# A change to a kernel

A Trainium2 kernel in raw Bass. Each change is traced through the code before it is run; then its result is given, and at the end why.

## The inputs

From the reference program:

~~~python
D_MODEL = 1024
BATCH = 1
SEQ = 512
DEPTH = 1
DEC_BATCH = 8
DEC_SEQ = 4
PAST_LEN = 2048
PAGE_SIZE = 128
HEAD_DIM = 64
ROT_DIM = HEAD_DIM // 4
ROPE_THETA = 500000.0
EPS = 1e-6
QB = 128
NEG = -1e30
A_HEADS = 8
A_PATTERNS = ((128, 1), (512, 4), (2048, 16))
A_BUF = 2048
B_HEADS = 8
B_KV = 2
B_REP = B_HEADS // B_KV
CMP_LEN = 32
CMP_STRIDE = 16
CMP_HIDDEN = 128
SEL_BLOCK = 64
SEL_TOPK = 16
WIN_B = 512
SEL_QB = 32
MEM_TOKENS = 256
MEM_HEADS = 4
MEM_HEAD_DIM = 128
D_FF = 2816
CONV_W = 3
A_WIDTH = A_HEADS * HEAD_DIM
B_WIDTH = B_HEADS * HEAD_DIM
IN_SIZES = (A_WIDTH, A_WIDTH, A_WIDTH, B_WIDTH, 6 * B_KV * HEAD_DIM, 3 * B_HEADS, 2 * D_MODEL)
IN_TOTAL = sum(IN_SIZES)
kernel_name = 'hybrid_dilated_nsa_memxattn_convffn_step'
~~~

The reference program's inputs, by name, type and shape:

~~~text
x_prompt: float32 [1, 512, 1024]
x_sample: float32 [8, 4, 1024]
cache_a_kv: float32 [1, 8, 2048, 2, 8, 64]
cache_b_kv: float32 [1, 160, 128, 4, 2, 64]
cache_b_win: float32 [1, 8, 512, 2, 2, 64]
cache_mem_kv: float32 [1, 8, 256, 2, 4, 128]
cache_ffn_conv: float32 [1, 8, 2, 5632]
page_table: int32 [8, 16]
mem_prompt: float32 [1, 256, 1024]
g_mix: float32 [1, 1024]
w_in: float32 [1, 1024, 4888]
g_qa: float32 [1, 64]
g_ka: float32 [1, 64]
g_qb: float32 [1, 64]
g_kb: float32 [1, 3, 64]
pe_cmp: float32 [1, 2, 32, 64]
w_cmp1: float32 [1, 2, 2048, 128]
w_cmp2: float32 [1, 2, 128, 64]
w_br_a: float32 [1, 512, 1024]
w_br_b: float32 [1, 512, 1024]
w_o: float32 [1, 1024, 1024]
g_xattn: float32 [1, 1024]
g_mem: float32 [1, 1024]
w_mq: float32 [1, 1024, 512]
w_mkv: float32 [1, 1024, 1024]
g_mq: float32 [1, 128]
g_mk: float32 [1, 128]
w_mo: float32 [1, 512, 1024]
g_ffn: float32 [1, 1024]
w_ffn_up: float32 [1, 1024, 5632]
w_conv: float32 [1, 3, 5632]
b_conv: float32 [1, 5632]
w_ffn_down: float32 [1, 2816, 1024]
~~~

## The kernel

This version passes the check below. Parts that the changes do not touch are left out, as marked.

~~~python
from contextlib import ExitStack
import numpy as np
import concourse.bass as bass
from concourse import mybir
F32 = mybir.dt.float32
I32 = mybir.dt.int32
ALU = mybir.AluOpType
ACT = mybir.ActivationFunctionType
AX_X = mybir.AxisListType.X
ds = bass.ds
P = 128
D = 1024
KD = D // P
T = 512
QT = T // P
NSEQ, S = 8, 4
SN = NSEQ * S
NT = T + SN
HALF = NT // 2
PAST, PAGE = 2048, 128
NPAGE = PAST // PAGE
HD = 64
# ... lines 23 to 28 left out
KF = FF // P
NTILE = 16
QA, KA, QB, KC, KS, KW, VC = 0, 4, 8, 12, 13, 14, 15
# ... lines 32 to 59 left out
def constants():
# ... lines 61 to 76 left out
    rows = np.arange(P)
    seq, qs = rows // 32, rows % 4
# ... lines 79 to 93 left out
    same = (seq[:, None] == seq[None, :]) & (qs[:, None] == qs[None, :]) & ((rows // 16)[:, None] == (rows // 16)[None, :])
# ... lines 95 to 98 left out
    for g in range(2):
        pick[g, 4 * (4 * g + seq) + qs, rows] = 1.0
    c["token_of_row"] = pick.transpose(1, 0, 2).reshape(SN, 2 * P)
    je = (rows % 16 // 4) * 2 + rows % 32 // 16
# ... lines 103 to 109 left out
def lay_out(x_prompt, x_sample, cache_a_kv, cache_b_kv, cache_b_win, cache_mem_kv, cache_ffn_conv, page_table,
# ... lines 111 to 165 left out
    a["pages_v"] = pg[:, :, 3].reshape(n_phys, PAGE, P)
# ... lines 167 to 198 left out
        self.engine, self.sem, self.n, self.offset = engine, sem, 0, None
# ... lines 200 to 224 left out
def project(nc, d, m, sem):
    with ExitStack() as mine:
        def sb(name, shape, dt=F32):
            return mine.enter_context(nc.sbuf_tensor(name, shape, dt))
        ps = m.ps
# ... lines 230 to 258 left out
        with nc.Block() as block:
            @block.sync
            def _(sp):
                for dst, name in ((m.ones, "ones"), (m.g_model, "g_model"), (head_ones, "head_ones"), (rot, "rot"),
                                  (cos, "cos"), (sin, "sin"), (g_heads, "g_heads"), (m.g_memh, "g_memh"),
                                  (m.ident, "ident")):
                    sp.dma_start(dst[:, :], d[name]).then_inc(const_in, 16)
                sp.wait_ge(x_in, 16)
                for j in range(NJOB):
                    if j >= RING:
                        sp.wait_ge(z_full, j - RING + 1)
                    src = d["w_proj"][order[j]] if j < NTILE else d["w_memk"][j - NTILE]
                    sp.dma_start(ring[:, j % RING], src).then_inc(chunk_in[j % RING], 16)
# ... lines 272 to 283 left out
            def _(act):
# ... lines 285 to 296 left out
                def roots(j):
                    c = slice(0, NT if j < NTILE else MTOK)
# ... lines 299 to 328 left out
            def _(pe):
                def sums(j, lhs, src, width, k_tiles):
                    for k in range(k_tiles):
                        if width == NT:
                            for a in range(2):
                                last = pe.matmul(ps[:, 4 + a, 0:HALF], lhs, src(k)[:, a * HALF:(a + 1) * HALF],
                                                 start=(k == 0), stop=(k == k_tiles - 1))
                        else:
                            last = pe.matmul(ps[:, 4, 0:width], lhs, src(k)[:, 0:width],
# ... lines 338 to 385 left out
                for u in range(NVAL):
# ... lines 387 to 394 left out
                    else:
                        n = P if u < QT else SN
                        for cols, out in ((slice(0, 512), wide[0:n]), (slice(512, VCOL), narrow[0:n, 0:VCOL - 512])):
                            for k in range(KD):
                                last = pe.matmul(out, h[:, k, u * P:u * P + n], w_val[:, k, cols],
# ... lines 400 to 402 left out
            def _(dve):
                step = Steps(dve, dve_step)
                def root_of(j, full, cols, divisor):
# ... lines 406 to 409 left out
                    reciprocal_root(dve, None, "dve", mean[:, 0:cols], root[:, 0:cols], scratch[:, 0:cols],
# ... lines 411 to 450 left out
def one(t, index, cols):
    return t[:, ds(index, 1), cols].rearrange("p a n -> p (a n)")
class Compress:
    GELU, CUBE = -2.0 * (2.0 / np.pi) ** 0.5, 0.044715
    def __init__(self, sb, sem, ps, w1, w2, bias, n, banks):
        self.ps, self.w1, self.w2, self.bias, self.n = ps, w1, w2, bias, n
# ... lines 457 to 512 left out
    def act_small(self, act, turn, kv, dst):
        act.wait_ge(self.small_full, turn + 1)
        n = self.n
        src = self.ps[:, self.small, 0:n - 1] if kv == 0 else self.ps[0:n - 1, self.small, P:2 * P]
        act.copy(dst, src).then_inc(self.small_out, 1)
def attend_prompt(nc, d, m, sem):
    with ExitStack() as mine:
        def sb(name, shape, dt=F32):
            return mine.enter_context(nc.sbuf_tensor(name, shape, dt))
        ps = m.ps
# ... lines 523 to 545 left out
        with nc.Block() as block:
            @block.sync
            def _(sp):
                for dst, name in ((w1, "w_cmp1"), (pe_col, "pe_cmp"), (w2, "w_cmp2"), (mask_dil, "mask_dil"),
                                  (mask_causal, "mask_causal"), (mask_cmp, "mask_cmp"), (live, "cmp_live")):
                    full = (slice(None),) * len(dst.shape)
                    sp.dma_start(dst[full], d[name]).then_inc(const_in, 16)
                sp.wait_ge(m.tokens_stored, 16 * 7)
            @block.gpsimd
            def _(pool):
                for dst, src in ((m.zs[:, :, :], m.z[:, :, T:NT]), (m.vas[:, :], m.va[0:SN, QT, :]),
                                 (m.vbs[:, :], m.vb[0:SN, QT, :]), (m.gates[:, :], m.gate[0:SN, QT, :])):
                    pool.tensor_copy(dst, src)
# ... lines 559 to 561 left out
                with pool.Fori(0, 4) as j:
                    for i in range(4):
                        e = i % 2
                        src = one(m.z, j + (QA if i < 2 else QB), slice(0, T))
                        pool.tensor_copy(q_pad[i][e * HD:(e + 1) * HD, :], src[e * HD:(e + 1) * HD, :])\
# ... lines 567 to 569 left out
            def _(act):
# ... lines 571 to 579 left out
                with act.Fori(0, 4) as j:
# ... lines 581 to 598 left out
                    for i in range(2):
                        act.wait_ge(ot_full, j * 2 + (i + 1))
                        act.copy(one(m.oa, j + 4 * i, slice(0, T)), ps[:, 4 + i, :]).then_inc(ot_out, 1)
            @block.tensor
            def _(pe):
# ... lines 604 to 618 left out
                with pe.Fori(0, 4) as j:
                    def scores(u):
# ... lines 621 to 623 left out
                        key = {DIL: lambda n: one(m.z, j + KA, slice(0, n)), SLC: lambda n: m.z[:, KS, 0:n],
# ... lines 625 to 640 left out
                    def values(u):
# ... lines 642 to 649 left out
                        else:
                            for k in range(qt + 1):
                                v = m.va[:, k, ds(j * P + e * HD, HD)] if kind == DIL else \
# ... lines 653 to 671 left out
            def _(dve):
# ... lines 673 to 684 left out
                with dve.Fori(0, 4) as j:
                    PER = 64
                    first, step.offset = step.n, j * PER
                    def finish_unit(u):
# ... lines 689 to 692 left out
                        if kind != DIL:
                            branch = (CMP, SLC, WIN).index(kind)
                            gate = m.gate[:, qt, ds(j * 2 + branch * 8 + e, 1)]
                            if kind == CMP:
                                step.done(dve.tensor_tensor(f, f, live[:, qt:qt + 1], ALU.mult))
                                step.wait()
                            step.done(dve.tensor_tensor(f, f, gate, ALU.mult))
                            step.wait()
                        o = (o_dil if kind == DIL else o_nsa)[:, qt, e * HD:(e + 1) * HD]
                        src = ps[:, 6 + u % 2, 0:HD]
                        dve.wait_ge(o_full, j * U + (u + 1))
                        if kind in (DIL, SLC):
                            dve.tensor_scalar(o, src, f, None, ALU.mult).then_inc(o_out, 1)
                        else:
                            dve.wait_ge(o_out, j * U + (u - 3))
                            dve.scalar_tensor_tensor(out=o, in0=src, scalar=f, in1=o, op0=ALU.mult, op1=ALU.add)\
                                .then_inc(o_out, 1)
                    for u in range(U + 6):
                        if u < U:
                            e, kind, qt = units[u]
                            n = width(u)
                            table = {DIL: mask_dil, SLC: mask_causal, WIN: mask_causal}.get(kind)
                            mask = mask_cmp[:, qt * NCMP_P:(qt + 1) * NCMP_P] if kind == CMP else table[:, T - n:T]
                            dve.wait_ge(s_full, j * U + (u + 1))
                            if u >= 4:
                                dve.wait_ge(pt_full, j * U + (u - 3))
                            dve.sem_inc(begun, 1)
                            dve.tensor_tensor_reduce(score[:, u % 4, 0:n], ps[:, u % 4, 0:n], mask, -SCALE, 3e38,
                                                     ALU.add, ALU.min, low[:, u % 8:u % 8 + 1]).then_inc(s_done, 1)
                        if u >= 6:
                            dve.wait_ge(e_done, j * U + (u - 5))
                            finish_unit(u - 6)
                    dve.wait_ge(ot_full, j * 2 + 2)
                    assert step.n - first == PER
                step.offset = None
def attend_sample(nc, d, m, sem):
    with ExitStack() as mine:
        def sb(name, shape, dt=F32):
            return mine.enter_context(nc.sbuf_tensor(name, shape, dt))
        ps = m.ps
# ... lines 733 to 739 stand in the diff
        s_win, s_cmp = sb("s_win", [P, 512 + SN]), sb("s_cmp", [P, NCMP_S])
        mask_dil, mask_win = sb("mask_sdil_sb", [P, NKEY_A + SN]), sb("mask_swin_sb", [P, 512 + SN])
        mask_new, pick = sb("mask_snew_sb", [P, SN]), sb("pick_sb", [SN, P])
        t_dil, t_slc = sb("t_dil", [P, 8, P]), sb("t_slc", [P, 18, P])
        t_win, t_cmp, t_cmpg = sb("t_win", [P, 5, P]), sb("t_cmp", [P, P]), sb("t_cmpg", [P, P])
        kc, vc = sb("skc", [P, NCMP_S]), sb("svc", [NCMP_S, 4, P])
        overlap, same = sb("overlap_sb", [NCMP_S, NBLK]), sb("same_sb", [P, P])
        forced, earlier = sb("forced_sb", [P, NBLK]), sb("earlier_sb", [P, NBLK * NBLK])
        gate_pick, gates = sb("gate_pick_sb", [P, 24]), sb("gates", [P, 24])
        o_rows = sb("o_rows", [P, 640])
        gate3, importance = sb("gate3", [P, 3]), sb("importance", [P, NBLK])
        points, drop = sb("points", [P, NBLK]), sb("drop", [P, NBLK])
        small = sb("small_s", [P, 16])
        low, total, factor = (lambda i: small[:, i:i + 1]), (lambda i: small[:, 4 + i:5 + i]), \
            (lambda i: small[:, 8 + i:9 + i])
        table = sb("page_table_sb", [1, NSEQ * NPAGE], I32)
        rank = t_slc[:, :, :].rearrange("p a b -> p (a b)")
        beats, ties = (rank[:, i * NBLK * NBLK:(i + 1) * NBLK * NBLK].rearrange("p (j i) -> p j i", i=NBLK)
                       for i in range(2))
# ... lines 759 to 765 stand in the diff
        q_zero, q_ready, k_pass = sem("q_zero"), sem("q_ready"), sem("k_pass")
        tile_full, tile_act, tile_dve = sem("tile_full"), sem("tile_act"), sem("tile_dve")
        new_full, new_out = sem("new_full"), sem("new_out")
        low_ready, exp_ready, prob_ready = sem("low_ready"), sem("sexp_ready"), sem("prob_ready")
        turn_full, turn_out = sem("turn_full"), sem("turn_out")
        imp_full, imp_out, points_full = sem("imp_full"), sem("imp_out"), sem("points_full")
        rows_out, so_full, so_out = sem("rows_out"), sem("so_full"), sem("so_out")
        dve_step, begun = sem("sample_dve_step"), sem("sample_begun")
        cmp = Compress(sb, sem, ps, w1, w2, m.cmp_bias, 128, (0, 6, 1))
        C, A, W, S_ = range(4)
        turns = [(1, s_cmp, [0], t_cmp), (2, s_cmp, [0], t_cmpg), (3, s_dil, [0, 1, 2, 3], t_dil),
                 (3, s_dil, [4, 5, 6, 7], t_dil), (4, s_win, [0, 1, 2, 3], t_win), (4, s_win, [4], t_win)] \
            + [(5, s_slc, list(range(a, min(a + 4, NB + 1))), t_slc) for a in range(0, NB + 1, 4)]
        NTURN = len(turns)
        with nc.Block() as block:
            @block.sync
            def _(sp):
                sp.dma_start(table[:, :], d["page_table"]).then_inc(table_in, 16)
# ... lines 784 to 799 stand in the diff
                                table[0:1, ds(seq * NPAGE + p4 * 4, 4)], engines=(mybir.EngineType.SP,), min_val=0,
                                max_val=d["pages_k"].shape[0] - 1)
                            for c, page in enumerate(at):
                                p = p4 * 4 + c
# ... lines 804 to 810 stand in the diff
                            sp.wait_ge(group_used, g + 1)
                            for dst, name in ((mask_dil, "mask_sdil"), (mask_win, "mask_swin"), (mask_new, "mask_snew")):
                                sp.dma_start(dst[:, :], d[name][ds(g, 1)].rearrange("a p n -> p (a n)"))\
                                    .then_inc(group_in, 16)
                            sp.dma_start(pick[:, :], d["token_of_row"][:, ds(g * P, P)]).then_inc(group_in, 16)
            @block.gpsimd
            def _(pool):
                pool.wait_ge(weights_in, 32)
                for dst, name in ((overlap, "overlap"), (same, "same_query"), (forced, "forced"),
                                  (earlier, "earlier"), (gate_pick, "gate_of_row")):
                    pool.dma_start(dst[:, :], d[name]).then_inc(const_in, 16)
                pool.sem_inc(dil_used, 2)
                pool.memset(q_dil[:, :, :], 0.0).then_inc(q_zero, 1)
                pool.memset(q_nsa[:, :], 0.0).then_inc(q_zero, 1)
                pool.wait_ge(q_zero, 2)
                with pool.Fori(0, 2) as g:
                    for e in range(2):
                        half = slice(e * HD, (e + 1) * HD)
                        for hp in range(4):
                            dst = q_dil[half, hp, :].rearrange("p (i h q) -> p i h q", i=4, q=S)[:, :, 2 * hp + e, :]
                            src = m.zs[half, QA + hp, ds(g * 16, 16)].rearrange("p (i q) -> p i q", q=S)
                            pool.tensor_copy(dst, src).then_inc(q_ready, 1)
                        for r in range(4):
                            dst = q_nsa[half, :].rearrange("p (i e r q) -> p i e r q", i=4, e=2, q=S)[:, :, e, r, :]
                            src = m.zs[half, QB + r, ds(g * 16, 16)].rearrange("p (i q) -> p i q", q=S)
                            pool.tensor_copy(dst, src).then_inc(q_ready, 1)
                    for load in range(8):
                        i, slot = load % 4, load % 2
                        seq = g * 4 + i
                        if load < 2 or load >= 6:
                            pool.wait_ge(dil_used, g * 4 + (load + 1 if load < 2 else load - 3))
                        else:
                            pool.wait_ge(tile_full, g * 32 + (8 * (load - 2) + 2))
                        name = "past_ka" if load < 4 else "past_va"
# ... lines 845 to 858 stand in the diff
                with act.Fori(0, 2) as g:
                    for i in range(4):
                        rows = slice(32 * i, 32 * i + 32)
                        def take(k):
                            act.wait_ge(tile_full, g * 32 + (8 * i + k + 1))
                            dst = {0: s_dil[rows, 0:448], 2: s_slc[rows, 0:512], 4: s_slc[rows, 1024:1536],
                                   6: s_win[rows, 0:512]}[k]
                            act.copy(dst, ps[rows, 2 + k % 4, 0:dst.shape[-1]]).then_inc(tile_act, 1)
                        turn = g * 8 + 2 * i
                        cmp.act_second(act, turn, 0)
                        cmp.act_second(act, turn + 1, 1)
                        cmp.act_exp(act, turn, 0)
                        cmp.act_exp(act, turn + 1, 1)
                        take(0)
                        if i > 0:
                            act.wait_ge(tile_full, g * 32 + 8 * i)
                        cmp.act_small(act, turn, 0, kc[:, :])
                        take(2)
                        take(4)
                        cmp.act_small(act, turn + 1, 1, vc[:, i, :])
                        take(6)
                    act.wait_ge(new_full, g * 1 + 1)
                    act.copy(s_dil[:, NKEY_A:], ps[:, 2, 0:SN])
                    act.copy(s_slc[:, PAST:], ps[:, 2, SN:2 * SN])
                    act.copy(s_win[:, 512:], ps[:, 2, 2 * SN:3 * SN])
                    act.copy(gates[:, :], ps[:, 3, 0:24]).then_inc(new_out, 1)
                    def exp(n, which, scores, scale):
                        act.wait_ge(low_ready, g * 4 + (n + 1))
                        act.activation(scores[:, :], scores[:, :], ACT.Exp, bias=low(which), scale=scale,
                                       accum_out=total(which)).then_inc(exp_ready, 1)
                    def take_turn(b):
                        _, scores, blocks, dst = turns[b]
                        act.wait_ge(turn_full, g * NTURN + (b + 1))
                        if b == 6:
                            act.wait_ge(low_ready, g * 4 + 4)
                        part = P if blocks[-1] * P + P <= scores.shape[1] else scores.shape[1] - blocks[-1] * P
                        bank = ps[:, 6 + b % 2, :]
                        if scores is s_cmp:
                            act.copy(dst[0:NCMP_S, :], bank[0:NCMP_S, 0:P]).then_inc(turn_out, 1)
                            return
                        whole = len(blocks) - (part < P)
                        if whole:
                            c = act.copy(dst[:, blocks[0]:blocks[0] + whole, :],
                                         bank[:, 0:whole * P].rearrange("p (a b) -> p a b", b=P))
                        if part < P:
                            c = act.copy(dst[0:part, blocks[-1], :], bank[0:part, whole * P:(whole + 1) * P])
                        c.then_inc(turn_out, 1)
                    exp(0, C, s_cmp, SCALE)
                    exp(1, A, s_dil, -1.0)
                    take_turn(0)
                    act.wait_ge(imp_full, g * 1 + 1)
                    act.copy(importance[:, :], ps[:, 4, 0:NBLK]).then_inc(imp_out, 1)
                    for b in range(1, 4):
                        take_turn(b)
                    exp(2, W, s_win, -1.0)
                    for b in range(4, 6):
                        take_turn(b)
# ... lines 916 to 922 stand in the diff
                pe.wait_ge(weights_in, 32)
                pe.wait_ge(const_in, 16 * 5)
                with pe.Fori(0, 2) as g:
                    pe.wait_ge(q_ready, g * 16 + 16)
                    for i in range(4):
                        slot, rows, cols = i % 2, slice(32 * i, 32 * i + 32), slice(32 * i, 32 * i + 32)
                        page = pages[:, slot, :].rearrange("p (n w) -> p n w", w=384)
                        rounds = g * 4 + (i // 2 + 1)
                        def chunks(kv):
                            v = page[:, :, kv * P:(kv + 1) * P].rearrange("p n (e s c) -> p e s n c", e=2, c=8)
                            return lambda s1: v[:, :, s1]
                        def room(k):
                            if k >= 4:
                                pe.wait_ge((tile_act, tile_dve)[k % 2], g * 16 + (4 * i + k // 2 - 1))
                            elif i > 0:
                                pe.wait_ge((tile_act, tile_dve)[k % 2], g * 16 + (4 * i + k // 2 - 1))
                        def dilated(k):
                            room(k)
                            for hp in range(4):
                                last = pe.matmul(ps[rows, 2 + k, 0:448], q_dil[:, hp, cols],
# ... lines 943 to 949 stand in the diff
                        pe.wait_ge(dil_in[slot], rounds * 16)
                        dilated(0)
                        dilated(1)
                        if i > 0:
                            pe.wait_ge(cmp.small_out, turn)
                        cmp.pe_small(pe, turn, 0)
                        for k in range(2, 6):
                            room(k)
                            pe.matmul(ps[rows, 2 + k % 4, :], q_nsa[:, cols], page[:, 4 * (k - 2):4 * (k - 1), 256:384],
                                      start=True, stop=True).then_inc(tile_full, 1)
# ... lines 960 to 967 stand in the diff
                            .then_inc(tile_full, 1)
                    pe.wait_ge(tile_act, g * 16 + 16)
                    pe.wait_ge(tile_dve, g * 16 + 16)
                    pe.wait_ge(cmp.small_out, g * 8 + 8)
                    for hp in range(4):
                        pe.matmul(ps[:, 2, 0:SN], q_dil[:, hp, :], m.zs[:, KA + hp, :], start=(hp == 0), stop=(hp == 3))
                    pe.matmul(ps[:, 2, SN:2 * SN], q_nsa[:, :], m.zs[:, KS, :], start=True, stop=True)
                    pe.matmul(ps[:, 2, 2 * SN:3 * SN], q_nsa[:, :], m.zs[:, KW, :], start=True, stop=True)
                    pe.wait_ge(group_in, g * 64 + 64)
                    pe.matmul(ps[:, 3, 0:24], pick[:, :], m.gates[:, :], start=True, stop=True).then_inc(new_full, 1)
                    def turn_bank(b):
                        need, scores, blocks, _ = turns[b]
                        pe.wait_ge(prob_ready, g * 5 + need)
                        if b >= 2:
                            pe.wait_ge(turn_out, g * NTURN + (b - 1))
                        for c, k in enumerate(blocks):
                            n = min(P, scores.shape[1] - k * P)
                            last = pe.transpose(ps[0:n, 6 + b % 2, c * P:(c + 1) * P], scores[:, k * P:k * P + n],
                                                m.ident[:, :])
                        last.then_inc(turn_full, 1)
                    turn_bank(0)
                    pe.wait_ge(turn_out, g * NTURN + 1)
                    pe.matmul(ps[:, 4, 0:NBLK], t_cmp[0:NCMP_S, :], overlap[:, :], start=True, stop=True)\
                        .then_inc(imp_full, 1)
                    pe.wait_ge(imp_out, g * 1 + 1)
                    pe.matmul(ps[:, 5, 0:NBLK], same[:, :], importance[:, :], start=True, stop=True)\
                        .then_inc(points_full, 1)
                    def dilated_values(i):
                        slot, rows = i % 2, slice(32 * i, 32 * i + 32)
                        pe.wait_ge(dil_in[slot], (g * 4 + (i // 2 + 3)) * 16)
                        for k in range(7):
                            pe.matmul(ps[rows, 2, :], t_dil[:, k, rows], dil[:, slot, k * 512:(k + 1) * 512],
                                      start=(k == 0), stop=False)
# ... lines 1001 to 1018 stand in the diff
                        turn_bank(b)
# ... lines 1020 to 1032 stand in the diff
                                            m.ident[:, :])
                    last.then_inc(so_full, 1)
                    pe.wait_ge(so_out, g * 10 + 10)
            @block.vector
            def _(dve):
                step = Steps(dve, dve_step)
                dve.wait_ge(const_in, 16 * 5)
                with dve.Fori(0, 2) as g:
                    PER = 67
                    first, step.offset = step.n, g * PER
                    for i in range(4):
                        rows = slice(32 * i, 32 * i + 32)
                        def take(k):
                            dve.wait_ge(tile_full, g * 32 + (8 * i + k + 1))
                            dst = {1: s_dil[rows, 448:896], 3: s_slc[rows, 512:1024], 5: s_slc[rows, 1536:2048],
                                   7: s_cmp[rows, :]}[k]
                            dve.tensor_copy(dst, ps[rows, 2 + k % 4, 0:dst.shape[-1]]).then_inc(tile_dve, 1)
                        turn = g * 8 + 2 * i
                        cmp.dve_inner(dve, step, turn, 0)
                        cmp.dve_inner(dve, step, turn + 1, 1)
                        cmp.dve_hidden(dve, step, turn, 0)
                        cmp.dve_hidden(dve, step, turn + 1, 1)
                        take(1)
                        take(3)
                        take(5)
                        take(7)
                    dve.wait_ge(tile_dve, g * 16 + 16)
                    step.done(dve.tensor_reduce(low(C), s_cmp[:, :], AX_X, ALU.max))
                    step.wait()
                    dve.tensor_scalar(low(C), low(C), -SCALE, None, ALU.mult).then_inc(low_ready, 1)
                    dve.wait_ge(group_in, g * 64 + 64)
                    dve.wait_ge(new_out, g * 1 + 1)
                    dve.wait_ge(tile_act, g * 16 + 16)
                    dve.sem_inc(begun, 1)
                    dve.tensor_tensor_reduce(s_dil[:, :], s_dil[:, :], mask_dil[:, :], -SCALE, 3e38, ALU.add,
                                             ALU.min, low(A)).then_inc(low_ready, 1)
                    step.done(dve.tensor_tensor(gates[:, :], gates[:, :], gate_pick[:, :], ALU.mult))
                    step.wait()
                    step.done(dve.tensor_reduce(gate3[:, :], gates[:, :].rearrange("p (b h) -> p b h", b=3),
                                                AX_X, ALU.add))
# ... lines 1073 to 1076 left out
                    dve.wait_ge(turn_full, g * NTURN + 1)
                    dve.tensor_scalar(s_cmp[:, :], s_cmp[:, :], gate3[:, 0:1], None, ALU.mult).then_inc(prob_ready, 1)
                    dve.wait_ge(exp_ready, g * 4 + 2)
                    step.done(dve.reciprocal(factor(A), total(A)))
                    step.wait()
                    dve.tensor_scalar(s_dil[:, :], s_dil[:, :], factor(A), None, ALU.mult).then_inc(prob_ready, 1)
                    dve.wait_ge(points_full, g * 1 + 1)
                    step.done(dve.tensor_tensor(points[:, :], ps[:, 5, 0:NBLK], forced[:, :], ALU.add))
                    step.wait()
                    other = points[:, :].unsqueeze(1).broadcast_to([P, NBLK, NBLK])
                    this = points[:, :].unsqueeze(2).broadcast_to([P, NBLK, NBLK])
                    step.done(dve.tensor_tensor(beats, other, this, ALU.is_gt))
                    step.done(dve.tensor_tensor(ties, other, this, ALU.is_equal))
                    step.wait()
                    step.done(dve.tensor_tensor(ties, ties, earlier[:, :].rearrange("p (j i) -> p j i", i=NBLK), ALU.mult))
                    step.wait()
                    step.done(dve.tensor_tensor(beats, beats, ties, ALU.add))
                    step.wait()
                    step.done(dve.tensor_reduce(drop[:, :], beats, AX_X, ALU.add))
                    step.wait()
                    step.done(dve.tensor_scalar(drop[:, :], drop[:, :], TOPK - 0.5, NEG, ALU.is_gt, ALU.mult))
                    dve.sem_inc(begun, 1)
                    dve.tensor_tensor_reduce(s_win[:, :], s_win[:, :], mask_win[:, :], -SCALE, 3e38, ALU.add,
                                             ALU.min, low(W)).then_inc(low_ready, 1)
                    step.done(dve.tensor_tensor(s_slc[:, PAST:], s_slc[:, PAST:], mask_new[:, :], ALU.add))
                    step.wait()
                    dve.sem_inc(group_used, 1)
                    past = s_slc[:, 0:PAST].rearrange("p (b t) -> p b t", t=64)
                    step.done(dve.tensor_tensor(past, past, drop[:, 0:32].unsqueeze(2).broadcast_to([P, 32, 64]),
                                                ALU.add))
                    step.wait()
                    step.done(dve.tensor_reduce(low(S_), s_slc[:, :], AX_X, ALU.max))
                    step.wait()
                    dve.wait_ge(exp_ready, g * 4 + 3)
                    step.done(dve.reciprocal(factor(W), total(W)))
                    step.wait()
                    step.done(dve.tensor_tensor(factor(W), factor(W), gate3[:, 2:3], ALU.mult))
                    step.wait()
                    dve.tensor_scalar(low(S_), low(S_), -SCALE, None, ALU.mult).then_inc(low_ready, 1)
                    dve.tensor_scalar(s_win[:, :], s_win[:, :], factor(W), None, ALU.mult).then_inc(prob_ready, 1)
                    dve.wait_ge(exp_ready, g * 4 + 4)
                    step.done(dve.reciprocal(factor(S_), total(S_)))
                    step.wait()
# ... lines 1120 to 1126 stand in the diff
                        half = slice(e * HD, (e + 1) * HD)
                        def new(tiles):
                            return m.oa[half, tiles, ds(g * 16 + T, 16)].rearrange("p r (i q) -> p r i q", q=S)
                        for hp in range(4):
                            a = ps[half, 4, hp * P:(hp + 1) * P].rearrange("p (i h q) -> p h i q", i=4, q=S)
                            dve.tensor_copy(new(slice(hp, hp + 1)), a[:, 2 * hp + e:2 * hp + e + 1]).then_inc(so_out, 1)
                        b = ps[half, 5, 0:P].rearrange("p (i e r q) -> p e r i q", i=4, e=2, q=S)[:, e]
                        dve.tensor_copy(new(slice(4, 8)), b).then_inc(so_out, 1)
                    assert step.n - first == PER
                step.offset = None
def finish(nc, d, m, sem):
    with ExitStack() as mine:
        def sb(name, shape, dt=F32):
            return mine.enter_context(nc.sbuf_tensor(name, shape, dt))
        ps = m.ps
        x, h = sb("fx", [P, KD, NT]), sb("fh", [P, KD, NT])
        ring = sb("ring", [P, RING, KD * P])
        mean, root, scratch = sb("fmean", [P, NT]), sb("froot", [P, NT]), sb("fscratch", [P, NT])
        merged = sb("merged", [P, KD, NT])
        q_mem, o_mem = merged[:, 0:MH, :], merged[:, MH:2 * MH, :]
        wide = sb("wide", [P, 2 * NSEQ * 1024])
        km = wide[:, 0:NSEQ * 1024].rearrange("p (n h t) -> p n h t", n=NSEQ, h=MH)
        vm = wide[:, NSEQ * 1024:].rearrange("p (n k f) -> p n k f", n=NSEQ, k=2)
        act_a = wide[:, 0:KF * NT].rearrange("p (f t) -> p f t", f=KF)
        prob = sb("m_prob", [P, 2, QT, MTOK])
        prob_t = sb("m_prob_t", [P, 2, T])
        low, total = sb("m_low", [P, QT]), sb("m_total", [P, QT])
        CW = 2 + T + NSEQ * 6
        u, c = sb("u", [P, 2, CW]), sb("c", [P, 2, CW])
        e_a, e_b = sb("e_a", [P, CW]), sb("e_b", [P, NT])
        s_keys = e_a[:, 0:MTOK].rearrange("p (k r) -> p k r", k=2)
        s_prob_t = e_a[:, MTOK:2 * MTOK].rearrange("p (k r) -> p k r", k=2)
        s_prob = e_b[:, 0:MTOK]
        w_conv, past = sb("w_conv_sb", [P, 2 * KF, 4]), sb("ffn_past_sb", [P, 2 * KF, 16])
        last_u = sb("last_u", [P, 2 * KF, 18])
        C0 = CW - 2
        T_O, T_Q, T_M, T_UP, T_DOWN = 32, 40, 44, 52, 96
        N_O, N_Q, N_M, N_UP, N_DOWN, N_ALL = 24, 32, 36, 40, 84, 108
        x_in, past_in, kv_in = sem("fx_in"), sem("past_in"), sem("kv_in")
# ... lines 1166 to 1183 left out
        with nc.Block() as block:
            @block.sync
            def _(sp):
                def load(chunk, slot):
                    src = d["w_close"][ds(chunk, 1)].rearrange("a p k n -> p (a k n)")
                    sp.dma_start(ring[:, slot, :], src).then_inc(chunk_in[slot], 16)
                sp.dma_start(x[:, :, :], d["x"]).then_inc(x_in, 16)
                sp.wait_ge(x_in, 16)
                for i in range(RING):
                    load(i, i)
                sp.dma_start(w_conv[:, :, :], d["w_conv"]).then_inc(past_in, 16)
                sp.dma_start(past[:, :, :], d["ffn_past"].rearrange("p f n r -> p f (n r)")).then_inc(past_in, 16)
                with sp.Fori(0, 2) as i:
                    for n in range(12):
                        sp.wait_ge(acc_full, i * 16 + (4 * (n // 3) + (1, 2, 4)[n % 3]))
                        load(i * 12 + (n + RING), n % 4)
                with sp.Fori(0, 2) as i:
                    for n in range(4):
                        sp.wait_ge(acc_full, i * 4 + (T_O + n + 1))
                        load(i * 4 + (N_O + n + RING), n)
                for n in range(4):
                    sp.wait_ge(acc_full, T_Q + n + 1)
                    load(N_Q + n + RING, n)
                for n in range(4):
                    sp.wait_ge(acc_full, T_M + 2 * n + 2)
                    load(N_M + n + RING, n)
                with sp.Fori(0, KF // 2) as i:
                    for n in range(4):
                        sp.wait_ge(acc_full, i * 4 + (T_UP + n + 1))
                        load(i * 4 + (N_UP + n + RING), n)
                for n in range(N_ALL - N_DOWN - RING):
# ... lines 1215 to 1218 left out
                    load(N_DOWN + n + RING, n % 4)
# ... lines 1220 to 1225 left out
            def _(pool):
# ... lines 1227 to 1229 left out
                with pool.Fori(0, KF) as f:
                    for p in range(2):
                        heads = u[:, p, 2 + T:].rearrange("p (n s) -> p n s", s=6)
                        src = one(past, f + p * KF, slice(0, 16)).rearrange("p (n r) -> p n r", r=2)
                        pool.tensor_copy(heads[:, :, 0:2], src).then_inc(past_put, 1)
                    for p in range(2):
                        pool.wait_ge(acc_out[p], f * 1 + (T_UP // 2 + 1))
                        dst = one(last_u, f + p * KF, slice(0, 18))
                        heads = u[:, p, 2 + T:].rearrange("p (n s) -> p n s", s=6)
                        pool.tensor_copy(dst[:, 0:2], u[:, p, T:T + 2])
                        pool.tensor_copy(dst[:, 2:18].rearrange("p (n r) -> p n r", r=2), heads[:, :, 4:6])\
# ... lines 1241 to 1337 left out
            def _(pe):
# ... lines 1339 to 1346 left out
                def tile(p, parts, rhs, ready=None):
                    k, total_k = 0, sum(n for _, _, n in parts)
                    for slot, w0, n in parts:
                        for w in range(n):
                            if ready is not None:
                                pe.wait_ge(ready[0], ready[1] + k + 1)
                            for a in range(2):
                                last = pe.matmul(ps[:, 2 * p + a, 0:HALF], ring[:, slot, (w0 + w) * P:(w0 + w + 1) * P],
# ... lines 1355 to 1473 left out
            def _(dve):
# ... lines 1475 to 1493 left out
                with dve.Fori(0, 2) as i:
                    PER = 4 * 5
                    first, step.offset = step.n, i * PER
                    for n in range(4):
# ... lines 1498 to 1503 left out
                        dst = one(merged, i * 4 + n, slice(0, NT))
                        for b, e, to in ((0, e_a[:, 0:NT], dst), (1, e_b[:, :], e_b[:, :])):
# ... lines 1506 to 1509 left out
                        step.done(dve.tensor_tensor(dst, dst, e_b[:, :], ALU.add))
                        step.wait()
                        dve.sem_inc(merged_ready, 1)
# ... lines 1513 to 1515 left out
                with dve.Fori(0, 2) as i:
                    for n in range(4):
                        add_to_x(one(x, i * 4 + n, slice(0, NT)), i * 4 + (T_O + n + 1), n).then_inc(acc_out[n % 2], 1)
                        dve.wait_ge(acc_out[n % 2], i * 2 + (T_O // 2 + n // 2 + 1))
                        dve.sem_inc(x_ready, 1)
# ... lines 1521 to 1535 left out
                def softmax(src, dst, prob_rows, low_ready, exp_ready, done, count):
                    n = len(prob_rows)
                    step.done(dve.tensor_reduce(dst, src, AX_X, ALU.max))
# ... lines 1539 to 1557 left out
                for n in range(KD):
                    add_to_x(x[:, n, :], T_M + n + 1, n).then_inc(acc_out[n % 2], 1)
                    dve.wait_ge(acc_out[n % 2], (T_M + n) // 2 + 1)
                    dve.sem_inc(x_ready, 1)
                norm(6, 2, 3)
                dve.wait_ge(past_in, 32)
                dve.sem_inc(a_ready, 1)
                with dve.Fori(0, KF) as f:
                    PER = 8
                    first, step.offset = step.n, f * PER
                    for p in range(2):
                        w = one(w_conv, f + p * KF, slice(0, 4))
# ... lines 1570 to 1588 left out
                    a = one(act_a, f, slice(0, NT))
# ... lines 1590 to 1596 left out
                for n in range(KD):
                    add_to_x(x[:, n, :], T_DOWN + n + 1, n).then_inc(acc_out[n % 2], 1)
                    dve.wait_ge(acc_out[n % 2], (T_DOWN + n) // 2 + 1)
                    dve.sem_inc(y_done, 1)
def program(nc, d, upto=9):
    with ExitStack() as ctx:
        def sem(name):
            return ctx.enter_context(nc.semaphore(name))
        def sb(name, shape, dt=F32):
            return ctx.enter_context(nc.sbuf_tensor(name, shape, dt))
# ... lines 1607 to 1610 left out
        m.ps = ctx.enter_context(nc.psum_tensor("ps", [P, 8, 512], F32))
# ... lines 1612 to 1649 left out
~~~

## The check

Each version is built for the chip and then run in the instruction-level simulator with its race detector on. The run must end, and the outputs must be finite and agree with the reference within bounds. A version can fail by a data race, a semaphore race, a deadlock, NaN or inf, wrong values, a read of memory that it has not written, or a refusal by the build. The simulator fills memory that was never written with NaN and refuses most reads of bytes that still belong to an earlier tile.

## Change 1, to the kernel above

~~~diff
--- before.py
+++ after.py
@@ -733,7 +733,8 @@
         NB = NPAGE
         pages = sb("pages", [P, 2, NB * 384])
         dil = sb("dil", [P, 2, 7 * 512])
-        win = sb("win", [P, 2, 512])
+        win = sb("win", [P, 4, 512])
+        PV = NPAGE * P
         w1, w2 = sb("sw1", [P, 2, 2, 8, P]), sb("sw2", [P, 320])
         q_dil, q_nsa = sb("q_dil", [P, 4, P]), sb("q_nsa", [P, P])
         s_dil, s_slc = sb("s_dil", [P, NKEY_A + SN]), sb("s_slc", [P, PAST + SN])
@@ -759,7 +760,7 @@
         table_in, weights_in, const_in = sem("table_in"), sem("sample_weights_in"), sem("sample_const_in")
         pages_in = [sem(f"pages_in{i}") for i in range(2)]
         dil_in = [sem(f"dil_in{i}") for i in range(2)]
-        win_in = [sem(f"win_in{i}") for i in range(2)]
+        win_in = [sem(f"win_in{i}") for i in range(4)]
         values_used, dil_used = sem("values_used"), sem("dil_used")
         loads_begun = sem("loads_begun")
         group_in, group_used = sem("group_in"), sem("group_used")
@@ -784,16 +785,17 @@
                 for dst, name in ((w1, "w_cmp1"), (w2, "w_cmp2")):
                     sp.dma_start(dst[(slice(None),) * len(dst.shape)], d[name]).then_inc(weights_in, 16)
                 sp.wait_ge(table_in, 16)
-                sp.sem_inc(values_used, 2)
+                sp.sem_inc(values_used, 4)
                 sp.sem_inc(group_used, 1)
                 with sp.Fori(0, 2) as g:
                     for load in range(8):
-                        i, slot = load % 4, load % 2
+                        i = load % 4
+                        slot, col = (i % 2, 0) if load < 4 else (min(i, 1), max(i - 1, 0) * PV)
                         seq = g * 4 + i
-                        if load < 2 or load >= 6:
-                            sp.wait_ge(values_used, g * 4 + (load + 1 if load < 2 else load - 3))
+                        if load < 2:
+                            sp.wait_ge(values_used, g * 4 + (1, 4)[load])
                         else:
-                            sp.wait_ge(tile_full, g * 32 + (8 * (load - 2) + 6))
+                            sp.wait_ge(tile_full, g * 32 + (8 * (load - 2 if load < 6 else 3) + 6))
                         sp.sem_inc(loads_begun, 1)
                         with sp.Fori(0, NB // 4) as p4:
                             _, at = nc.values_load_multi_w_load_instructions(
@@ -804,7 +806,7 @@
                                 if load < 4:
                                     dst, src = pages[:, slot, ds(p * 384, 384)], d["pages_k"]
                                 else:
-                                    dst, src = pages[:, slot, ds(p * P, P)], d["pages_v"]
+                                    dst, src = pages[:, slot, ds(p * P + col, P)], d["pages_v"]
                                 sp.dma_start(dst, src[ds(page, 1)].rearrange("a p n -> p (a n)"))\
                                     .then_inc(pages_in[slot], 16)
                         if load == 0:
@@ -845,14 +847,14 @@
                         pool.sem_inc(loads_begun, 1)
                         pool.dma_start(dil[:, slot, :], d[name][ds(seq, 1)].rearrange("a p h n -> p (a h n)"))\
                             .then_inc(dil_in[slot], 16)
-                        if load < 2 or load >= 6:
-                            pool.wait_ge(values_used, g * 4 + (load + 1 if load < 2 else load - 3))
+                        if load < 4:
+                            pool.wait_ge(values_used, g * 4 + (i + 1))
                         else:
-                            pool.wait_ge(tile_full, g * 32 + (8 * (load - 2) + 7))
+                            pool.wait_ge(tile_full, g * 32 + (8 * i + 7))
                         src = d["past_kw"][ds(seq, 1)].rearrange("a p n -> p (a n)") if load < 4 else \
                             d["past_vw"][ds(seq, 1)].rearrange("a p h n -> p (a h n)")
                         pool.sem_inc(loads_begun, 1)
-                        pool.dma_start(win[:, slot, :], src).then_inc(win_in[slot], 16)
+                        pool.dma_start(win[:, i, :], src).then_inc(win_in[i], 16)
                     pool.wait_ge(new_full, g + 1)
             @block.scalar
             def _(act):
@@ -916,7 +918,7 @@
                     exp(3, S_, s_slc, SCALE)
                     for b in range(6, NTURN):
                         take_turn(b)
-                    act.wait_ge(values_used, g * 4 + 6)
+                    act.wait_ge(values_used, g * 4 + 8)
                     act.copy(o_rows[:, 0:512], ps[:, 2, :]).then_inc(rows_out, 1)
             @block.tensor
             def _(pe):
@@ -943,7 +945,7 @@
                                                  dil[:, slot, hp * NKEY_A + k * 448:hp * NKEY_A + k * 448 + 448],
                                                  start=(hp == 0), stop=(hp == 3))
                             last.then_inc(tile_full, 1)
-                        pe.wait_ge(pages_in[slot], rounds * (16 * NB))
+                        pe.wait_ge(pages_in[slot], (g * (3, 5)[slot] + (i // 2 + 1)) * (16 * NB))
                         turn = g * 8 + 2 * i
                         cmp.pe_project(pe, 0, chunks(0))
                         cmp.pe_project(pe, 1, chunks(1))
@@ -960,8 +962,8 @@
                         pe.wait_ge(cmp.small_out, turn + 1)
                         cmp.pe_small(pe, turn + 1, 1)
                         room(6)
-                        pe.wait_ge(win_in[slot], rounds * 16)
-                        pe.matmul(ps[rows, 4, :], q_nsa[:, cols], win[:, slot, :], start=True, stop=True)\
+                        pe.wait_ge(win_in[i], (g * 2 + 1) * 16)
+                        pe.matmul(ps[rows, 4, :], q_nsa[:, cols], win[:, i, :], start=True, stop=True)\
                             .then_inc(tile_full, 1)
                         room(7)
                         pe.matmul(ps[rows, 5, 0:NCMP_S], q_nsa[:, cols], kc[:, :], start=True, stop=True)\
@@ -1001,18 +1003,19 @@
                         pe.matmul(ps[rows, 2, :], t_dil[0:SN, 7, rows], m.vas[:, :], start=False, stop=True)\
                             .then_inc(dil_used, 1)
                     def nsa_values(i):
-                        slot, rows = i % 2, slice(32 * i, 32 * i + 32)
-                        rounds = g * 4 + (i // 2 + 3)
+                        rows = slice(32 * i, 32 * i + 32)
                         out = ps[rows, 3, 0:P]
                         pe.matmul(out, t_cmpg[0:NCMP_S, rows], vc[:, i, :], start=True, stop=False)
                         pe.matmul(out, t_slc[0:SN, NB, rows], m.vbs[:, 0:P], start=False, stop=False)
                         pe.matmul(out, t_win[0:SN, 4, rows], m.vbs[:, P:2 * P], start=False, stop=False)
-                        pe.wait_ge(pages_in[slot], rounds * (16 * NB))
+                        slot, col = min(i, 1), max(i - 1, 0) * PV
+                        pe.wait_ge(pages_in[slot], (g * (3, 5)[slot] + (3, 3, 4, 5)[i]) * (16 * NB))
                         for k in range(NB):
-                            pe.matmul(out, t_slc[:, k, rows], pages[:, slot, k * P:(k + 1) * P], start=False, stop=False)
-                        pe.wait_ge(win_in[slot], rounds * 16)
+                            v = pages[:, slot, col + k * P:col + (k + 1) * P]
+                            pe.matmul(out, t_slc[:, k, rows], v, start=False, stop=False)
+                        pe.wait_ge(win_in[i], (g * 2 + 2) * 16)
                         for k in range(4):
-                            last = pe.matmul(out, t_win[:, k, rows], win[:, slot, k * P:(k + 1) * P], start=False,
+                            last = pe.matmul(out, t_win[:, k, rows], win[:, i, k * P:(k + 1) * P], start=False,
                                              stop=(k == 3))
                         last.then_inc(values_used, 1)
                     for b in range(1, 4):
@@ -1020,13 +1023,15 @@
                     pe.wait_ge(turn_out, g * NTURN + 4)
                     for i in range(2):
                         dilated_values(i)
-                    for b in range(4, NTURN):
+                    for b in range(4, 6):
+                        turn_bank(b)
+                    for i in range(2, 4):
+                        dilated_values(i)
+                    for b in range(6, NTURN):
                         turn_bank(b)
                     pe.wait_ge(turn_out, g * NTURN + NTURN)
                     for i in range(4):
                         nsa_values(i)
-                        if i < 2:
-                            dilated_values(i + 2)
                     pe.wait_ge(rows_out, g * 2 + 2)
                     for f in range(5):
                         last = pe.transpose(ps[:, 4 + f // 4, (f % 4) * P:(f % 4 + 1) * P], o_rows[:, f * P:(f + 1) * P],
@@ -1120,7 +1125,7 @@
                     step.done(dve.tensor_tensor(factor(S_), factor(S_), gate3[:, 1:2], ALU.mult))
                     step.wait()
                     dve.tensor_scalar(s_slc[:, :], s_slc[:, :], factor(S_), None, ALU.mult).then_inc(prob_ready, 1)
-                    dve.wait_ge(values_used, g * 4 + 6)
+                    dve.wait_ge(values_used, g * 4 + 8)
                     dve.tensor_copy(o_rows[:, 512:640], ps[:, 3, 0:P]).then_inc(rows_out, 1)
                     dve.wait_ge(so_full, g + 1)
                     for e in range(2):
~~~

### Trace

1. The hunks, in order.
 - `win` grows from `[P, 2, 512]` to `[P, 4, 512]`, and `PV = NPAGE * P` = 2048 is new.
 - `win_in` grows from two semaphores to four.
 - SP: `values_used` starts at 4. Value loads 4..7 go to (slot, col) = (0,0), (1,0), (1,PV), (1,2PV). The waits on `values_used` and `tile_full` change.
 - SP: the value destination becomes `ds(p * P + col, P)`, still counted on `pages_in[slot]`.
 - Pool: window loads use `win[:, i]` and `win_in[i]`, with new waits.
 - ACT: the `values_used` threshold before the bank 2 copy goes from 6 to 8. DVE gets the same change before its bank 3 copy.
 - PE: new `pages_in` and `win_in` thresholds, and new operands in `nsa_values`.
 - PE: `dilated_values(2)` and `dilated_values(3)` move ahead of turns 6 and up.

2. Space and bounds. `win` adds 2*512*4 = 4096 bytes per partition. The tensors under `m` and inside `Compress` are mostly left out, so a total cannot be formed. A page slot is NB*384 = 6144 elements. The last value tile ends at 4096 + 2048 = 6144, so it fits exactly. In `nsa_values` the slice `pages[:, slot, col + k * P:...]` names the same columns that the SP wrote with p = k. Its operand stays a [128,128] fp32 SBUF slice, legal for a moving operand.

3. Is a page slot overwritten too early?
 - Group 0: load 0 waits for 1 and load 1 for 4, both met by `sp.sem_inc(values_used, 4)`.
 - Loads 2 and 3 wait for `tile_full` 6 and 14, the sixth tile of sequences 0 and 1. The tiles after it do not read the page.
 - Load 4 waits for 22 (sequence 2, last K user of slot 0). Loads 5, 6 and 7 all wait for 8*3+6 = 30 (sequence 3, last K user of slot 1). The Trainium skill states that matmuls complete in program order, so the earlier projections are covered.
 - Group 1: load 0 waits for 5 = 4+1. Slot 0 held only the values of sequence 0, so that suffices. Load 1 waits for 8, after all four `nsa_values`. The overwrite suspicion closes at these waits.

4. Windows. In group 1, load i < 4 waits for 4+i+1, when `nsa_values(i)` has finished with `win[:, i]`. Load 4+i waits for g*32+8*i+7, and the seventh tile is the window matmul of sequence i. Each `win_in[i]` receives two increments of 16 per group, and its readers wait for (2g+1)*16 and (2g+2)*16. The second load cannot start before the first was consumed, so each threshold has one possible set of increments.

5. Do the totals on `pages_in` agree? Slot 0 gets loads 0, 2, 4: three per group. Slot 1 gets loads 1, 3, 5, 6, 7: five per group. One load is 16 DMAs of 16, or 256.
 - K waits in group 0 are slot 0 at 256 and 512, slot 1 at 256 and 512.
 - Value waits are i=0: slot 0 at 768; i=1, 2, 3: slot 1 at 768, 1024, 1280.
 - In group 1 the bases are 3*256 = 768 and 5*256 = 1280, so the value waits are 1536, then 2048, 2304, 2560.
 The totals are right, so no reader waits for a count that never arrives.

6. Which increments can meet each threshold? For K on slot 1, load 3 waits for `tile_full` 14. The PE produces that after `pe.wait_ge(pages_in[1], 256)`, so load 1 has landed before load 3 begins. Load 5 waits for 30, produced after the wait for 512, so load 3 has landed too. The count is 512 when load 5 starts.
 Load 6 then waits for the same 30, since `load - 2 if load < 6 else 3` gives 3, and load 7 does likewise. Neither waits for load 5 to land or be consumed. SP issues 48 DMAs, all with `.then_inc(pages_in[slot], 16)` on `pages_in[1]`, and all may be in flight together.
 `nsa_values(1)` waits for 768 and then reads columns 0..2047. That value can consist of 512, part of load 5, and completions from load 6 or 7. The wait for 1024 can likewise be met by load 7 while load 6 is incomplete.

7. Could something else order those completions? `values_load_multi_w_load_instructions` reads `table`, not `pages`, and `sp.sem_inc(loads_begun, 1)` only marks an issue. One issuing queue does not help: the Trainium skill's DMA page says completion is not FIFO per issuing engine, and that two in-flight DMAs sharing a semaphore can pass an intermediate wait before the earlier one has landed. PE waits before i=1 (`turn_out`, `dil_in`, `pages_in[0]`, `win_in[0]`) concern other transfers. Late arrival of the PE makes completion likely in time but adds no order. The suspicion stands for both groups.

8. Does the old schedule contain this partial wait? Load 7 on slot 1 waited for `values_used` 4, raised by `nsa_values(1)`, after load 5's wait. Only one load per slot was outstanding, and its wait covered all 16 pages. The change removes that separation.

9. The moved dilated work. The PE issues turns 4 and 5, then `dilated_values(2)` and `(3)`, which wait for loads 6 and 7 of `dil`. Pool issues those once `dil_used` reaches g*4+3 and g*4+4, which `dilated_values(0)` and `(1)` supply from the initial 2. Pool's window load 4 waits for tile 7 and load 5 for tile 15, both long past. No cycle appears. `t_dil` is complete at `turn_out` 4, and turns 4 and 5 write `t_win`, so the operands stay intact. ACT is copying from banks 6 and 7 while the PE writes bank 2.

10. Bank 2 and 3 evacuation. In group 0, 4+4 = 8 is met only after `nsa_values(3)`, behind every `dilated_values` on the PE. ACT reads bank 2 and DVE reads bank 3, with `rows_out` at 2 before the output transposes. Group 1 uses 12. Next-group increments lie behind `so_out`, so no later increment satisfies these waits early.

11. Weighing. Destinations, totals, windows and bank ordering close. The fault is the three concurrent value loads on `pages_in[1]`, with intermediate waits at 768 and 1024 that different increments can meet. It is a property of the dependency graph, independent of whether the data is late in one simulated run. The unordered read of `pages` is its consequence; the semaphore race is met first. The forecast is a semaphore race report, first at the slot 1 value loads of group 0. The remaining doubt is whether the detector orders transfers of one queue.

Verdict before the run: it fails with a semaphore race (chance of passing: 12 in 100).

### Result

The version failed with a semaphore race.

~~~text
SemaphoreRace: PE (I-4944) waits for semaphore $152 pages_in1 >= 768, which can be met by SP (I-3654) (incremented it to 528), SP (I-3669) (incremented it to 544), SP (I-3684) (incremented it to 560), SP (I-3699) (incremented it to 576), SP (I-3654) (incremented it to 592), SP (I-3669) (incremented it to 608), SP (I-3684) (incremented it to 624), SP (I-3699) (incremented it to 640), SP (I-3654) (incremented it to 656), SP (I-3669) (incremented it to 672), SP (I-3684) (incremented it to 688), SP (I-3699) (incremented it to 704), SP (I-3654) (incremented it to 720), SP (I-3669) (incremented it to 736), SP (I-3684) (incremented it to 752), SP (I-3699) (incremented it to 768) and also by SP (I-3886) (incremented it to 1040), SP (I-3901) (incremented it to 1056), SP (I-3916) (incremented it to 1072), SP (I-3931) (incremented it to 1088), SP (I-3886) (incremented it to 1104), SP (I-3901) (incr
~~~

## Trying a fix

Step 6 found it: PE I-4944's wait, `pages_in1 >= 768`, counts SP I-3654 to I-3699 (528 to 768), but I-3886 onward (from 1040, load 7; message cut) can also meet it. Loads 6 and 7 need semaphores of their own; that keeps them concurrent and also mends the 1024 wait.

~~~diff
--- before.py
+++ after.py
@@ -759,5 +759,5 @@
                        for i in range(2))
         table_in, weights_in, const_in = sem("table_in"), sem("sample_weights_in"), sem("sample_const_in")
-        pages_in = [sem(f"pages_in{i}") for i in range(2)]
+        pages_in = [sem(f"pages_in{i}") for i in range(4)]
         dil_in = [sem(f"dil_in{i}") for i in range(2)]
         win_in = [sem(f"win_in{i}") for i in range(4)]
@@ -809,5 +809,5 @@
                                     dst, src = pages[:, slot, ds(p * P + col, P)], d["pages_v"]
                                 sp.dma_start(dst, src[ds(page, 1)].rearrange("a p n -> p (a n)"))\
-                                    .then_inc(pages_in[slot], 16)
+                                    .then_inc(pages_in[slot if load < 6 else load - 4], 16)
                         if load == 0:
                             sp.wait_ge(group_used, g + 1)
@@ -946,5 +946,5 @@
                                                  start=(hp == 0), stop=(hp == 3))
                             last.then_inc(tile_full, 1)
-                        pe.wait_ge(pages_in[slot], (g * (3, 5)[slot] + (i // 2 + 1)) * (16 * NB))
+                        pe.wait_ge(pages_in[slot], (g * 3 + (i // 2 + 1)) * (16 * NB))
                         turn = g * 8 + 2 * i
                         cmp.pe_project(pe, 0, chunks(0))
@@ -1010,5 +1010,5 @@
                         pe.matmul(out, t_win[0:SN, 4, rows], m.vbs[:, P:2 * P], start=False, stop=False)
                         slot, col = min(i, 1), max(i - 1, 0) * PV
-                        pe.wait_ge(pages_in[slot], (g * (3, 5)[slot] + (3, 3, 4, 5)[i]) * (16 * NB))
+                        pe.wait_ge(pages_in[i], (g * (3, 3, 1, 1)[i] + (3, 3, 1, 1)[i]) * (16 * NB))
                         for k in range(NB):
                             v = pages[:, slot, col + k * P:col + (k + 1) * P]
~~~

`pages_in[0]` and `pages_in[1]` each receive three loads per group, each begun after the PE consumed the previous one; `pages_in[2]` and `pages_in[3]` receive one. Waits become 768, 768, 256, 256, then 1536, 1536, 512, 512, each with one possible set of increments. Two more semaphores are needed, likely within those available. A second fault behind the first report, in the window or bank order, remains possible, but those waits hold when recounted. Chance of passing: 88 in 100.

The patched version passed the check.

It was not run on a chip. The patch cures the fault: loads 5, 6 and 7 may still be in flight together. It adds no wait and takes back no part of the change; its cost is two more semaphores. Semaphores of their own are not the only cure: in change 1, `(3, 5, 5, 5)[i]` in place of `(3, 3, 4, 5)[i]` would make the PE wait for all three loads before `nsa_values(1)`; that was not run. No run tested a hunk alone.

## Why change 1 failed

By the Trainium skill's page on DMA bandwidth and descriptors, completion is not FIFO per issuing engine, and in-flight DMAs that share a semaphore can let a wait pass before the DMA it is meant for has landed. Where DMA loads count on one semaphore, an increment that a wait does not count is safe only when ordered after that wait or after the increments it counts. The passing kernel had that order: load 7 waited on `values_used` until `nsa_values(1)` had consumed load 5. A chip could thus read stale values; not run.

The trace in hindsight. The forecast of the trace was right, and step 6 decided it. The report settles step 11's doubt as far as this case needs: the detector does not take load 7's completions as ordered after load 5's, although SP issues both.

Step 2 could form no space total, because allocations are left out. The patched version keeps the `win` growth, the moved `dilated_values` and the `values_used` thresholds of `g * 4 + 8`, and it passed, so the space question of step 2 closes for this check, and the findings of steps 9 and 10 on deadlock and evacuation hold in it.

To carry over. When a change lets several DMA loads that count on one semaphore be in flight together, check each intermediate threshold: every increment that it does not count must be ordered after the wait or after the increments that it counts. Where that order is missing, add it, give the loads separate semaphores, or wait for the total of all of them.
